# A change to a kernel

A Trainium2 kernel in raw Bass. Each change is traced through the code before it is run; then its result is given, and at the end why.

## The inputs

From the reference program:

~~~python
D_MODEL = 1024
BATCH = 1
SEQ = 256
DEPTH = 2
GRID_W = 64
CTX_LEN = 256
EPS = 1e-6
N_BRANCH = 4
BRANCH_W = 512
POOL_GROUPS = 4
POOL_GC = BRANCH_W // POOL_GROUPS
POOL_WINDOWS = (2, 4, 8, 16)
DIFF_HEADS = 4
DIFF_DH = 64
DIFF_DV = BRANCH_W // DIFF_HEADS
DIFF_QBLOCK = 128
ROPE_BASE = 10000.0
SGU_GROUPS = 4
SGU_GC = BRANCH_W // SGU_GROUPS
SGU_CHUNK = 128
NA_HEADS = 8
NA_DH = BRANCH_W // NA_HEADS
NA_WIN_R = 8
NA_WIN_C = 16
N_EXPERTS = 16
EC_CAPACITY = 2
D_EXPERT = 1024
COL_SIZES = (
    DIFF_HEADS * 2 * DIFF_DH,
    BRANCH_W,
    BRANCH_W,
    BRANCH_W,
    DIFF_HEADS * 2 * DIFF_DH,
    BRANCH_W,
    BRANCH_W,
    BRANCH_W,
    BRANCH_W,
    N_BRANCH * D_MODEL,
)
KV_COLS = sum(COL_SIZES[:4])
IN_COLS = sum(COL_SIZES)
kernel_name = "hybrid_gated_branch_dit_block"
_drawn_inputs = setup_inputs
def setup_inputs(seed: int = 0) -> dict:
    key = jax.random.key(seed)
    ks = jax.random.split(key, 24)
    nrm = lambda k, shape, s: jax.random.normal(k, shape, jnp.float32) * s
    D, L, E, F = D_MODEL, DEPTH, N_EXPERTS, D_EXPERT
    return {
        'x': nrm(ks[0], (BATCH, SEQ, D), 1.0),
        'c': nrm(ks[1], (BATCH, D), 1.0),
        'ctx': nrm(ks[2], (BATCH, CTX_LEN, D), 1.0),
        'c_ctx': nrm(ks[3], (D,), 1.0),
        'w_mod': nrm(ks[4], (L, D, 6 * D), 0.5 * D ** -0.5),
        'b_mod': nrm(ks[5], (L, 6 * D), 0.02),
        'norm1_g': 1.0 + nrm(ks[6], (L, D), 0.02),
        'norm2_g': 1.0 + nrm(ks[7], (L, D), 0.02),
        'w_in': nrm(ks[8], (L, D, IN_COLS), D ** -0.5),
        'pool_w': nrm(ks[9], (L, POOL_GROUPS, POOL_GC, POOL_GC), POOL_GC ** -0.5),
        'pool_scale': 1.0 + nrm(ks[10], (L, BRANCH_W), 0.1),
        'diff_lambda': nrm(ks[11], (L, 4, DIFF_DH), 0.1),
        'diff_subln_g': 1.0 + nrm(ks[12], (L, DIFF_DV), 0.02),
        'sgu_norm_g': 1.0 + nrm(ks[13], (L, BRANCH_W), 0.02),
        'sgu_w': nrm(ks[14], (L, SGU_GROUPS, SGU_CHUNK, SGU_CHUNK), SGU_CHUNK ** -0.5),
        'sgu_b': 1.0 + nrm(ks[15], (L, SGU_GROUPS, SGU_CHUNK), 0.1),
        'na_rpb': nrm(ks[16], (L, NA_HEADS, 2 * NA_WIN_R - 1, 2 * NA_WIN_C - 1), 0.1),
        'w_br': nrm(ks[17], (L, N_BRANCH, BRANCH_W, D), BRANCH_W ** -0.5),
        'w_out': nrm(ks[18], (L, D, D), D ** -0.5),
        'router_w': nrm(ks[19], (L, D, E), D ** -0.5),
        'moe_w1': nrm(ks[20], (L, E, D, F), D ** -0.5),
        'moe_w3': nrm(ks[21], (L, E, D, F), D ** -0.5),
        'moe_w2': nrm(ks[22], (L, E, F, D), F ** -0.5),
        'final_g': 1.0 + nrm(ks[23], (D,), 0.02),
    }
def setup_inputs(seed=0):
    import zlib
    import numpy as np
    out = dict(_drawn_inputs(seed))
    spreads = {}
    factors = {'norm1_g': 5.33,
     'norm2_g': 5.848,
     'diff_lambda': 3.451,
     'diff_subln_g': 8.0,
     'sgu_norm_g': 8.0,
     'sgu_b': 3.22,
     'na_rpb': 8.0,
     'final_g': 2.908}
    for name, (base, spread) in spreads.items():
        noise = np.random.default_rng([zlib.crc32(name.encode()), seed]).standard_normal(out[name].shape)
        drawn = base * np.exp(spread * noise) if base else spread * noise
        out[name] = __import__('jax').numpy.asarray(drawn.astype(out[name].dtype))
    for name, factor in factors.items():
        out[name] = (out[name] * factor).astype(out[name].dtype)
    return out
~~~

## The kernel

This version passes the check below. Parts that the changes do not touch are left out, as marked.

~~~python
import math
from contextlib import ExitStack
import numpy as np
import concourse.bass as bass
from concourse import mybir
D = 1024
T = 256
L = 2
GRID_W = 64
NBR = 4
E = 16
CAP = 2 * T // E
# ... lines 13 to 16 left out
KD = D // 128
MQ = 256
PQ = D // MQ
NEG = -1.0e30
NSLOT = 6
ESLOT = 12
EXTRA = NSLOT // 2
GROUPS = [("su", "f", 3584), ("sv", "t", 4096), ("pz", "f", 3072), ("dk", "f", 0), ("dv", "t", 512),
# ... lines 25 to 32 left out
C_ID, C_FLIP, C_PERM = 0, 128, 256
C_COS, C_SIN = 384, 640
C_TRI, C_ONE = 896, 1024
C_IOTA, C_MASK = 1152, 1184
C_SELC, C_SELR, C_SELY = 1248, 1250, 1506
# ... lines 38 to 44 stand in the diff
S_ALL = S_B + 4 * KD * L
def shape_constants():
    c = np.zeros((128, C_ALL), np.float32)
    p = np.arange(128)
    c[:, C_ID:C_ID + 128] = np.eye(128)
# ... lines 50 to 78 left out
        self.sem, self.per_layer = sem, per_layer
    def at(self, layer, count):
        return self.sem, sum(self.per_layer[:layer]) + count
# ... lines 82 to 159 left out
def unit_events(u):
    mods = [("mod", m) for m in u["mod"]]
    events = [("gates", 0)] + mods[:-1] + [("gates", 1)] + mods[-1:] + [("proj", None)]
    n, k, order = len(u["att"]), len(events), []
# ... lines 164 to 167 left out
def paired(v, k):
    return v.rearrange("t (j p r) -> t j r p", p=128, r=2)[:, k // 2, k % 2, :]
def build(nc, A, out):
# ... lines 171 to 173 left out
    AX = mybir.AxisListType
    ds = bass.ds
    ctx = ExitStack()
    with ctx:
        def sb(name, shape, dt=f32, where=ctx):
            return where.enter_context(nc.sbuf_tensor(name, shape, dt))
        def signal(name, *per_layer):
            return Signal(ctx.enter_context(nc.semaphore(name)), list(per_layer))
        def counter(name):
            return ctx.enter_context(nc.semaphore(name))
# ... lines 184 to 190 left out
        cst = sb("cst", [128, C_ALL])
        par = sb("par", [128, P_ALL])
        stay = sb("stay", [128, S_ALL])
        bm = sb("bm", [6 * PQ, L, MQ])
        work = sb("work", [128, 9, 512])
        small = sb("small", [128, 256])
        cond = sb("cond", [128, KD, 32])
# ... lines 198 to 204 stand in the diff
        msk = sb("msk", [128, 2, 2 * E])
        place = sb("place", [128, 2, 2, E])
        with ExitStack() as mixers:
            wr = sb("wr", [128, 2, 2, 1024], f32r, mixers)
            hTr = sb("hTr", [128, 2, KD, 2 * T], f32r, mixers)
        with ExitStack() as moe:
            e_wr = sb("e_wr", [128, 2, 2048], f32, moe)
            e_h = sb("e_h", [128, 4, 2048], f32, moe)
        PS = ctx.enter_context(nc.psum_tensor("PS", [128, 8, 512], f32))
# ... lines 214 to 229 left out
        mT = [x_flat[:, :].rearrange("p (k t) -> p k t", k=KD), x_flat[:, 2 * D:].rearrange("p (k t) -> p k t", k=KD)]
        g1b = unit_of(6).rearrange("p (a b) -> p a b", a=2)
# ... lines 232 to 237 stand in the diff
        xspace = [ring[:, 2 * e:2 * e + 2, :].rearrange("p a b -> p (a b)") for e in range(EXTRA)]
        xsT = unit_of(6)[:, 0:1024].rearrange("p (a b) -> p a b", a=KD)
        hid = unit_of(6)[:, 1024:2048]
        sil = unit_of(7)[:, 1024:2048]
        toks = sil
# ... lines 243 to 251 left out
        ident = cst[:, C_ID:C_ID + 128]
        cosT, sinT = cst[:, C_COS:C_COS + T], cst[:, C_SIN:C_SIN + T]
        iota1 = cst[:, C_IOTA:C_IOTA + CAP]
        ss, ms, rstd = small[:, 0:4], small[:, 4:8], small[:, 8:12]
# ... lines 256 to 266 left out
        rmx, rsum, rinv = small[:, 128:132], small[:, 132:136], small[:, 136:140]
        p_t = work[:, 0:4, :].rearrange("p (a b) c -> p a b c", a=2)
        at = work[:, 4:6, :]
        on = work[:, 6, :]
        sgt = work[:, 7:9, :]
        mix_tmp = lambda c: unit_of(7)[:, 1024 + 512 * (c % 2):1536 + 512 * (c % 2)]
        NT = [2 * streams(l) for l in range(L)]
        norms = [(0, 0, 2), (0, 1, streams(0)), (1, 0, 2), (1, 1, streams(1)), (2, 0, 1)]
        loaded = [counter(f"slot_loaded{i}") for i in range(NSLOT)]
        e_loaded = [counter(f"expert_loaded{i}") for i in range(ESLOT)]
        e_freed = [counter(f"expert_freed{i}") for i in range(ESLOT)]
# ... lines 278 to 281 left out
        par_loaded = counter("par_loaded")
# ... lines 283 to 290 left out
        mod_sum = signal("mod_sum", *MS)
# ... lines 292 to 298 stand in the diff
        NN = [2 * n for _, _, n in norms]
# ... lines 300 to 315 stand in the diff
        w_act = signal("w_act", *[n["act"] for _, n in WU])
        w_dve = signal("w_dve", *[n["dve"] for _, n in WU])
# ... lines 318 to 354 left out
        x_back = counter("x_back")
# ... lines 356 to 364 stand in the diff
        affT_made = signal("affT_made", 1, 1)
# ... lines 366 to 432 left out
        def mod_of(l, n):
# ... lines 434 to 436 left out
                n -= MOD0
# ... lines 438 to 452 stand in the diff
            n = {"act": 0, "dve": 0}
# ... lines 454 to 458 left out
        def _(sync):
# ... lines 460 to 465 left out
            def load_items(lo, hi):
                for n in range(lo, hi):
                    kind, l, idx, _ = items[n]
# ... lines 469 to 480 left out
                    elif idx < NW:
                        _, form, c = GROUPS[idx // 4]
# ... lines 483 to 539 left out
        def _(pe):
            def mm(o, a, b, first, last):
                return nc.tensor.matmul(o, a, b, start=first, stop=last)
# ... lines 543 to 546 left out
            def three(o, wh, wl, ah, al, first, last, weights_move):
                if weights_move:
                    mm(o, ah, wh, first, False)
                    mm(o, ah, wl, False, False)
                    return mm(o, al, wh, False, last)
                mm(o, wh, ah, first, False)
                mm(o, wh, al, False, False)
                return mm(o, wl, ah, False, last)
            bc = [0, 0]
            def mod_post(l, n):
# ... lines 557 to 559 left out
                if part % 3 == 2:
                    for s in range(streams(ml) if part == 2 else 1):
# ... lines 562 to 567 left out
                        mm(PS[:, bc[l] % 2, 0:MQ], pick, modp[:, n % 2, :], True, True).then_inc(gate_bc.sem, 1)
# ... lines 569 to 577 left out
            def mod_chunk(l, n, half_):
# ... lines 579 to 581 left out
                if half_ == 0:
# ... lines 583 to 586 left out
                    if l == 0 and n == MOD0:
                        pe.wait_ge(*mod_ready.at(0, 1))
                    if n == (MOD0 if l == 0 else 0) + len(mod_steps(l)[0]):
                        pe.wait_ge(*mod_ready.at(l, 3 if l == 0 else 1))
# ... lines 591 to 600 left out
                    i.then_inc(mod_sum.sem, 1)
                    return
# ... lines 603 to 617 stand in the diff
            for n in range(MOD0):
                mod_chunk(0, n, 0)
                mod_chunk(0, n, 1)
# ... lines 621 to 633 stand in the diff
                    if bank in held:
                        o = held[bank]
                        pe.wait_ge(*own(o, w_act, w_dve).at(l, o["nth"]))
                for u in units:
# ... lines 638 to 659 left out
                    if u["kind"] == "w":
                        q = u["q"]
# ... lines 662 to 668 stand in the diff
                        i.then_inc(chunk_sum.sem, 1)
                    elif u["kind"] == "rope":
# ... lines 671 to 673 left out
                        for c in range(2):
                            i = mm(bank[:, c * T:(c + 1) * T], cst[:, C_PERM:C_PERM + 128],
                                   region[u["name"]][:, 2 * u["pair"] + c, 0:T], True, True)
                        i.then_inc(aux_sum.sem, 1)
                    elif u["kind"] == "pool":
                        g = u["g"]
                        pe.wait_ge(*pooled.at(l, g + 1))
                        mm(bank[:, 0:tok], par[:, P_POOLW + g * 128:P_POOLW + (g + 1) * 128],
                           region["pz"][:, g, 0:tok], True, True).then_inc(aux_sum.sem, 1)
                    else:
                        g = u["g"]
                        pe.wait_ge(par_loaded, 16 * (l + 1))
# ... lines 686 to 797 left out
                for s in range(7):
                    pe.sem_inc(e_freed[s], 1)
# ... lines 800 to 826 left out
                for m in range(2, NT[l]):
                    output(KD - 2, m)
# ... lines 829 to 853 stand in the diff
                                            aff[:, j, 0:NS, :].rearrange("p a b -> p (a b)"), ident)
                i.then_inc(affT_made.sem, 1)
                pe.wait_ge(*mask_ready.at(l, 1))
                for j in range(2):
                    i = nc.tensor.transpose(PS[:, 2, j * 32:j * 32 + NS * E], afR[0:NS * E, 0, j * 128:(j + 1) * 128],
                                            cst[0:NS * E, C_ID:C_ID + NS * E])
# ... lines 860 to 866 left out
                W = G * CAP
                def when(sig, n, k, i):
                    sem, val = sig.at(l, k)
                    pe.wait_ge(sem, i * n + val)
                def gather(i):
                    when(sel_ready, NS, NS, i)
                    for h in range(2):
                        for j in range(2):
                            for s in range(NS):
                                m = 2 * s + j
                                ins = nc.tensor.matmul(PS[s * W:(s + 1) * W, 6 + h, :], selp[:, m * W:(m + 1) * W],
                                                       xn[:, m, h * 512:(h + 1) * 512], start=(j == 0), stop=(j == 1),
                                                       tile_position=(0, s * W))
                        ins.then_inc(gathered.sem, 1)
                def turn_tokens(i):
                    for bk, copied in enumerate((tok_act, tok_dve)):
                        when(copied, 1, 1, i)
                        for k4 in range(4):
                            ins = nc.tensor.transpose(PS[:, 2 + bk, k4 * 128:(k4 + 1) * 128],
                                                      paired(toks, 4 * bk + k4), ident)
                        ins.then_inc(xs_made.sem, 1)
                def turn_weights(i):
                    when(selg_ready, NS, NS, i)
                    for m in range(NT[l]):
                        ins = nc.tensor.transpose(PS[:, 6, m * 128:(m + 1) * 128], selg[:, m, :], ident)
                    ins.then_inc(combT_made.sem, 1)
                def turn_hidden(i):
                    when(hid_ready, 2, 2, i)
                    for bk in range(2):
                        for k4 in range(4):
                            k = 4 * bk + k4
                            ins = nc.tensor.transpose(PS[:, bk, k4 * 128:(k4 + 1) * 128],
                                                      paired(hid, k), ident)
                        ins.then_inc(hidT_made.sem, 1)
                def expert(i, first, w):
# ... lines 902 to 904 left out
                    for j in range(4):
# ... lines 906 to 911 left out
                        for kk in range(2):
                            k = 2 * j + kk
                            for h in range(2):
                                for g in range(G):
                                    extra, s, _ = e_place(n + g, first)
                                    space = espace[s] if extra is None else xspace[extra]
                                    ins = nc.tensor.matmul(
# ... lines 919 to 921 left out
                                    if kk == 1 and h == 1 and not (j == 3 and g == G - 1):
                                        ins.then_inc(e_freed[s] if extra is None else extra_used, 1)
                        n += G
                    ins.then_inc(done_.sem, 1)
                    when(done_, 1, 1, i)
                    pe.sem_inc(e_freed[e_place(n - 1, first)[1]], 1)
# ... lines 928 to 936 left out
                def pack(i, first, last):
# ... lines 938 to 942 left out
                    if not first:
                        when(comb_x, 2 * NT[l], 2 * NT[l], i - 1)
# ... lines 945 to 949 left out
                    turn_weights(i)
# ... lines 951 to 956 stand in the diff
                with pe.Fori(1, NP[l] - 1) as i:
                    pack(i, False, False)
                pack(NP[l] - 1, False, True)
                combine(NP[l] - 1)
                pe.wait_ge(*comb_x.at(l, 2 * NT[l] * NP[l]))
        @block.scalar
        def _(act):
# ... lines 964 to 967 left out
            def high(l, j):
# ... lines 969 to 971 left out
                act.wait_ge(loaded[slot], 16 * (use + 1))
# ... lines 973 to 1009 stand in the diff
                    part_high(t)
                part_high(len(pairs) - 1)
            act.wait_ge(x_loaded, 32)
            for l in range(L):
                NS = streams(l)
                tok = NS * T
# ... lines 1016 to 1024 stand in the diff
                n_aux = 0
                for u in units:
# ... lines 1027 to 1032 left out
                    if u["kind"] == "pool":
                        g = u["g"]
                        act.wait_ge(*aux_sum.at(l, n_aux))
                        nc.scalar.activation(region["pz"][:, g, 0:tok], bank[:, 0:tok], ACT.Copy,
                                             scale=par[:, P_PSC + g:P_PSC + g + 1]).then_inc(w_act.sem, 1)
# ... lines 1038 to 1050 left out
                    elif u["name"] == "dq":
                        nc.scalar.activation(o, bank[:, 0:w], ACT.Copy, scale=0.125).then_inc(w_act.sem, 1)
                    else:
                        nc.scalar.activation(o, bank[:, 0:w], ACT.Copy).then_inc(w_act.sem, 1)
                blocks, nb = BL[l], NB[l]
                tr, tr_n = TU[l]
                def attention(i_):
                    for u in tr:
                        if u["slot"] == i_ and u["kind"] == "o":
                            kind, s, qt, _ = blocks[4 * u["g"]]
# ... lines 1061 to 1069 left out
                    if i_ < nb:
# ... lines 1071 to 1076 left out
                        for a in range(2):
                            ins = nc.scalar.activation(p_t[:, i_ % 2, a, 0:nk], PS[:, a, 0:nk], ACT.Exp,
                                                       bias=nmx[:, i_ % 2, a:a + 1],
                                                       accum_out=rs[:, i_ % 2, a:a + 1])
# ... lines 1081 to 1113 left out
                def projection_high(n):
# ... lines 1115 to 1120 left out
                    nc.scalar.activation(wbr[:, n % 2, 0, :], ring[:, slot, 0:512], ACT.Copy).then_inc(wbr_hi.sem, 1)
# ... lines 1122 to 1144 left out
                for k in range(KD):
# ... lines 1146 to 1149 left out
                    nc.scalar.activation(hTr[:, 0, k, 0:tok], mT[l][:, k, :], ACT.Copy, scale=0.5).then_inc(m_hi.sem, 1)
                if l == 0:
                    act.wait_ge(*m_lo.at(l, KD))
                    act.dma_start(x[:, 0:2, :], A["x"].rearrange("o (m p) d -> p (o m) d", p=128)).then_inc(x_back, 16)
# ... lines 1154 to 1167 stand in the diff
                def token_copy(i):
                    when(gathered, 2, 1, i)
                    nc.scalar.activation(toks[:, 0:512], PS[:, 6, :], ACT.Copy).then_inc(tok_act.sem, 1)
                def pack(i, last):
                    when(h1_sum, 1, 1, i)
                    for h in range(2):
                        nc.scalar.activation(sil[:, h * 512:(h + 1) * 512], PS[:, h, :], ACT.Silu)\
# ... lines 1175 to 1182 left out
                    nc.scalar.activation(combT[:, 0:NT[l], :].rearrange("p a b -> p (a b)"), PS[:, 6, 0:NT[l] * 128],
                                         ACT.Copy).then_inc(combT_ready.sem, 1)
# ... lines 1185 to 1190 left out
        def _(pool):
            steps = [0]
            def step(ins):
                steps[0] += 1
                ins.then_inc(pool_step, 1)
                pool.wait_ge(pool_step, steps[0])
# ... lines 1197 to 1208 left out
            def norm_roots(nn, n_streams):
                for s in range(n_streams):
                    pool.wait_ge(*sq_done.at(nn, 2 * s + 2))
                    c = slice(2 * s, 2 * s + 2)
                    inverse_root(ss[:, c], ms[:, c], rstd[:, c], 2, 1.0 / D, rstd_done.sem)
            pool.memset(cond[:, :, :], 0.0).then_inc(cond_ready, 1)
            pool.memset(half, -0.5).then_inc(half_ready, 1)
            pool.wait_ge(half_ready, 1)
            for l in range(L):
# ... lines 1218 to 1224 stand in the diff
                    pool.wait_ge(*mod_ready.at(0, 1))
                load_bias(l)
# ... lines 1227 to 1235 left out
                for g, w in enumerate(POOL_W):
# ... lines 1237 to 1248 left out
                    for e in range(2):
                        cnt = cst[:, C_CNT + g * 16 + 8 * e:C_CNT + g * 16 + 8 * e + 8].unsqueeze(1).broadcast_to([128, NS, 8])
                        o = e * (T - 8)
                        step(pool.tensor_tensor(nxt[:, 0:NS, o:o + 8], cur[:, 0:NS, c0 + o:c0 + o + 8], cnt, ALU.mult))
                    pool.tensor_tensor(z, nxt[:, 0:NS, 0:T], z, ALU.subtract).then_inc(pooled.sem, 1)
# ... lines 1254 to 1256 left out
                pool.tensor_tensor(tb, tb, cst[:, C_MASK:C_MASK + GRID_W].unsqueeze(1).broadcast_to([128, 48, GRID_W]),
                                   ALU.add).then_inc(bias_masked.sem, 1)
# ... lines 1259 to 1264 stand in the diff
        def _(dve):
            steps = [0]
            def step(ins):
                steps[0] += 1
                ins.then_inc(dve_step, 1)
                dve.wait_ge(dve_step, steps[0])
            def low(l, j):
                if j >= NC_ALL:
                    return
                slot, _ = item_at["chunk", l, j]
                dve.wait_ge(*w_hi.at(l, j + 1))
                nc.vector.tensor_tensor(wr[:, j % 2, 1, :], ring[:, slot, :], wr[:, j % 2, 0, :].bitcast(f32),
                                        ALU.subtract).then_inc(w_lo.sem, 1)
# ... lines 1278 to 1280 left out
            def mod_columns(l, ml, norm, sec):
# ... lines 1282 to 1284 left out
                shift, scale = (stay[:, b:b + KD].unsqueeze(1).broadcast_to([128, 2, KD])
                                for b in (S_B + KD * (4 * ml + 2 * norm), S_B + KD * (4 * ml + 2 * norm + 1)))
                step(nc.vector.scalar_tensor_tensor(out=modA[:, norm, :, :], in0=cols[:, 1, :, :], scalar=1.0, in1=scale,
                                                    op0=ALU.add, op1=ALU.add))
                for s in range(2):
                    step(nc.vector.tensor_tensor(modA[:, norm, s, :], modA[:, norm, s, :], stay[:, g0:g0 + KD], ALU.mult))
                nc.vector.tensor_tensor(modB[:, norm, :, :], cols[:, 0, :, :], shift, ALU.add).then_inc(mod_ready.sem, 1)
            def normalise(nn, s):
                dve.wait_ge(*rstd_done.at(nn, s + 1))
# ... lines 1294 to 1319 stand in the diff
                        part_low(t - 2)
                    part_low(t - 1)
                part_low(len(pairs) - 1)
# ... lines 1323 to 1330 left out
            for l in range(L):
                NS = streams(l)
                tok = NS * T
                lam_init = 0.8 - 0.6 * math.exp(-0.3 * l)
                if l:
                    normalise(2 * l, 0)
# ... lines 1337 to 1346 stand in the diff
                nc.vector.reduce_sum(lam[:, 0:2], lt, axis=AX.X).then_inc(lam_prod.sem, 1)
                dve.wait_ge(*lam_exp.at(l, 1))
                step(nc.vector.tensor_tensor(lam[:, 4:5], lam[:, 3:4], lam[:, 2:3], ALU.subtract))
                step(nc.vector.tensor_scalar(lam[:, 5:6], lam[:, 4:5], -lam_init, None, ALU.add))
                nc.vector.tensor_scalar(subg, par[:, P_SUBG:P_SUBG + 1], 1.0 - lam_init, None, ALU.mult)\
# ... lines 1352 to 1355 left out
                for u in units:
# ... lines 1357 to 1359 left out
                    if u.get("by") == "dve":
                        bank = PS[:, u["bank"], :]
                        if u["kind"] == "rope":
                            dve.wait_ge(*aux_sum.at(l, n_aux))
                            two = region[u["name"]][:, 2 * u["pair"]:2 * u["pair"] + 2, 0:T]
                            turned = work[:, 4, :].rearrange("p (a b) -> p a b", a=2)
# ... lines 1366 to 1368 left out
                            nc.vector.tensor_tensor(two, two, turned, ALU.add).then_inc(w_dve.sem, 1)
                            dve.wait_ge(*w_dve.at(l, u["nth"]))
                        elif u["kind"] == "f":
# ... lines 1372 to 1380 left out
                            nc.vector.tensor_tensor(u_, u_, t_, ALU.mult).then_inc(w_dve.sem, 1)
# ... lines 1382 to 1483 left out
                def projection_low(n):
                    if n >= NM:
                        return
                    slot, _ = item_at["br", l, n]
# ... lines 1488 to 1496 left out
                for u in MERGE[l]:
# ... lines 1498 to 1503 left out
                    for (what, arg), after in zip(events, events[1:] + [(None, None)]):
# ... lines 1505 to 1508 left out
                        elif what == "proj":
# ... lines 1510 to 1520 left out
                            if first:
                                dve.sem_inc(merged.sem, 1)
# ... lines 1523 to 1537 left out
                        branch_low(4 + n - HALF)
                for k in range(EARLY, KD):
# ... lines 1540 to 1548 stand in the diff
                    xs_ = x[:, m, h * 512:(h + 1) * 512]
                    nc.vector.tensor_tensor(xs_, xs_, mix_tmp(c), ALU.add).then_inc(mix_x.sem, 1)
                for c in range(2 * NT[l]):
                    dve.wait_ge(*mix_sum.at(l, c + 1))
                    if c >= 2:
# ... lines 1554 to 1567 stand in the diff
                for m in range(NT[l]):
                    ins = nc.vector.tensor_scalar(aff[:, m % 2, m // 2, :], rex[:, m, :], rinv[:, m:m + 1], None, ALU.mult)
                ins.then_inc(aff_ready.sem, 1)
                step(nc.vector.memset(selg[:, :, :], 0.0))
                RE = NS * E
                dve.wait_ge(*affT_made.at(l, 1))
                step(nc.vector.tensor_copy(afT[0:RE, :], PS[0:RE, 1, 0:T]))
# ... lines 1575 to 1587 left out
                nc.vector.tensor_tensor(place[:, :, 0:NS, :].rearrange("p j s e -> p j (s e)"),
                                        PS[:, 3, 0:64].rearrange("p (j e) -> p j e", j=2)[:, :, 0:RE],
                                        msk[:, :, 0:RE], ALU.mult).then_inc(place_ready.sem, 1)
                dve.wait_ge(*place_ready.at(l, 1))
                def when(sig, n, k, i):
                    sem, val = sig.at(l, k)
# ... lines 1594 to 1674 left out
    pairs = lambda v: np.ascontiguousarray(v.reshape(PQ, 128, 2).transpose(1, 0, 2).reshape(128, KD))
    wide = lambda v: np.broadcast_to(v.reshape(1, -1), (128, v.size))
    par = np.zeros((L, 128, P_ALL), np.float32)
# ... lines 1678 to 1696 left out
    d.update(par=par, stay=stay, cst=shape_constants(), final_g=np.ascontiguousarray(wide(a["final_g"])))
# ... lines 1698 to 1709 left out
~~~

## The check

Each version is built for the chip and then run in the instruction-level simulator with its race detector on. The run must end, and the outputs must be finite and agree with the reference within bounds. A version can fail by a data race, a semaphore race, a deadlock, NaN or inf, wrong values, a read of memory that it has not written, or a refusal by the build. The simulator fills memory that was never written with NaN and refuses most reads of bytes that still belong to an earlier tile. The race detector takes semaphore waits and drains, with what follows from them, as order. Queue order serves between TensorE's matmuls and transposes, except in the row-tile case below; on another engine it does not order a compute instruction's write after an earlier compute instruction's read, whatever the distance. It also counts as data races, when nothing orders them, two engines on one PSUM bank and 32-partition quadrant, reads included; two matmuls from different row tiles of one tiling mode into one bank and quadrant; and two Pool instructions in which different Q7 cores both read or both write the same 16 partitions, the cores being counted from each operand's start partition. A wait on an engine's compute instruction covers its earlier compute instructions. Most reads of SBUF or PSUM bytes last written under another tensor's name are refused, padding included.

## Change 1, to the kernel above

~~~diff
--- before.py
+++ after.py
@@ -38,7 +38,6 @@
 C_CNT = 1634
 C_ALL = C_CNT + 4 * 16
 P_POOLW, P_SGUW, P_RW, P_SGUB, P_LAM = 0, 512, 1024, 1152, 1664
-RW_COLS = KD * E + 128 - E
 P_PSC, P_SUBG, P_SGUG = 1920, 1924, 1925
 P_ALL = 1929
 S_N1, S_N2, S_C, S_B = 0, 16, 32, 48
@@ -198,7 +197,9 @@
         modp = sb("modp", [128, 2, MQ])
         modA = sb("modA", [128, 2, 2, KD])
         modB = sb("modB", [128, 2, 2, KD])
-        rwr = sb("rwr", [128, 2, RW_COLS], f32r)
+        rwm = sb("rwm", [128, 2, KD, E])
+        rconst = sb("rconst", [128, 2, E])
+        lgt = sb("lgt", [128, 4, E])
         selp = sb("selp", [128, 256])
         rex = sb("rex", [128, 4, E])
         aff = sb("aff", [128, 2, 2, E])
@@ -232,6 +233,7 @@
         htmp = unit_of(6).rearrange("p (a b) -> p a b", a=4)
         g2r = unit_of(7)[:, 0:D]
         xn = work[:, 0:8, :].rearrange("p (m a) b -> p m (a b)", m=4)
+        xT = work[:, 0:8, :].rearrange("p (m a) b -> p m (a b)", m=4)
         sq_junk = nab_all[:, 2048:3072]
         espace = [arena[:, 0, :], arena[:, 1, :], arena[:, 2, :], arena[:, 3, :], nab_all[:, 0:2048],
                   arena[:, 4, :], arena[:, 5, :], e_wr[:, 0, :], e_wr[:, 1, :], e_h[:, 0, :], e_h[:, 1, :], e_h[:, 2, :]]
@@ -292,7 +294,7 @@
         mod_part = signal("mod_part", *MS)
         mod_cols = signal("mod_cols", 3, 1)
         mod_ready = signal("mod_ready", 3, 1)
-        MODULATED = [(0, 1), (0, 2), (0, 3), (1, 1)]
+        MODULATED = [(0, 1), (0, 3), (0, 2), (1, 1)]
         NGB = [PQ * streams(l) + PQ for l in range(L)]
         gate_bc = signal("gate_bc", *NGB)
         gate_rows = signal("gate_rows", *NGB)
@@ -300,16 +302,15 @@
         sq_done = signal("sq_done", *NN)
         rstd_done = signal("rstd_done", *[n for _, _, n in norms])
         xn_ready = signal("xn_ready", *NN)
-        xt_ready = signal("xt_ready", *[4 * n for _, _, n in norms[:4]])
-        tmp_act = signal("tmp_act", *[2 * n for _, _, n in norms[:4]])
-        tmp_dve = signal("tmp_dve", *[2 * n for _, _, n in norms[:4]])
-        h_hi = signal("h_hi", *[4 * n for _, _, n in norms[:4]])
-        h_lo = signal("h_lo", *[4 * n for _, _, n in norms[:4]])
+        xt_ready = signal("xt_ready", 8, 8)
+        tmp_act = signal("tmp_act", 4, 4)
+        tmp_dve = signal("tmp_dve", 4, 4)
+        h_hi = signal("h_hi", 8, 8)
+        h_lo = signal("h_lo", 8, 8)
         w_hi = signal("w_hi", NC_ALL, NC_ALL)
         w_lo = signal("w_lo", NC_ALL, NC_ALL)
         chunk_sum = signal("chunk_sum", NC_ALL, NC_ALL)
-        rw_hi = signal("rw_hi", 1, 1)
-        rw_lo = signal("rw_lo", 1, 1)
+        rw_scaled = signal("rw_scaled", 1, 1)
         WU = [w_units(l) for l in range(L)]
         aux_sum = signal("aux_sum", *[sum(u["kind"] in AUX for u in us) for us, _ in WU])
         tile_sum = signal("tile_sum", *[max(u.get("sums", 0) for u in us) for us, _ in WU])
@@ -356,9 +357,13 @@
         mix_sum = signal("mix_sum", *[2 * n for n in NT])
         mix_gated = signal("mix_gated", *[2 * n for n in NT])
         mix_x = signal("mix_x", *[2 * n for n in NT])
-        logitsT = signal("logitsT", 1, 1)
-        logits_copied = signal("logits_copied", 1, 1)
-        logits = signal("logits", 1, 1)
+        turned_x = signal("turned_x", *[2 * n for n in NT])
+        turned_act = signal("turned_act", *[n - 1 for n in NT])
+        turned_dve = signal("turned_dve", *[n + 1 for n in NT])
+        shift_logits = signal("shift_logits", 1, 1)
+        shift_copied = signal("shift_copied", 1, 1)
+        logits = signal("logits", *NT)
+        logits_ready = signal("logits_ready", *NT)
         r_max = signal("r_max", 1, 1)
         r_exp = signal("r_exp", *NT)
         aff_ready = signal("aff_ready", 1, 1)
@@ -438,15 +443,17 @@
             first, second = mod_steps(l)
             return (first + second)[n]
         block = ctx.enter_context(nc.Block())
-        def tr_banks(nn, n_streams):
-            if nn == 0:
+        def tr_banks(l):
+            if l == 0:
                 return [(s, kp) for s in range(2) for kp in range(4)]
-            return [(s, kp) for kp in range(4) for s in range(n_streams)]
-        def mod_pairs(nn, n_streams):
-            order = tr_banks(nn, n_streams)
-            return [(s, kp, order.index((s, kp))) for kp in range(4) for s in range(n_streams)]
+            return [(s, kp) for kp in range(4) for s in range(2)]
+        def mod_pairs(l):
+            order = tr_banks(l)
+            return [(s, kp, order.index((s, kp))) for kp in range(4) for s in range(2)]
         def mod_bank(l, n):
             return 5 + n % 2 if l == 0 and n < MOD0 else 7
+        def pool_adds(l):
+            return 2 * NT[l] - 4
         def own(u, a, d):
             return a if u["by"] == "act" else d
         def last_of(units, name, kind):
@@ -603,15 +610,14 @@
                 nc.tensor.matmul(o[0:2, :], cst[0:6 * PQ, C_ID + q:C_ID + q + 1].broadcast_to([6 * PQ, 2]), bm[:, ml, :],
                                  start=False, stop=True, tile_position=(0, 0), skip_group_check=True)\
                     .then_inc(mod_sum.sem, 1)
-            def transposes(nn, banks):
+            def transposes(l, banks):
                 for s, kp in banks:
-                    pe.wait_ge(*xn_ready.at(nn, 2 * s + 2))
+                    pe.wait_ge(*xn_ready.at(2 * l, 2 * s + 2))
                     for kk in range(2):
                         for j in range(2):
                             k = 2 * kp + kk
-                            row = xn[:, 2 * s + j, :]
                             i = nc.tensor.transpose(PS[:, 4 * s + kp, kk * T + j * 128:kk * T + (j + 1) * 128],
-                                                    paired(row, k) if nn % 2 else row[:, k * 128:(k + 1) * 128], ident)
+                                                    xn[:, 2 * s + j, k * 128:(k + 1) * 128], ident)
                     i.then_inc(xt_ready.sem, 1)
             pe.wait_ge(consts_loaded, 48)
             pe.wait_ge(cond_ready, 2)
@@ -621,13 +627,13 @@
                 if n:
                     mod_post(0, n - 1)
                 if n == MOD0 - 2:
-                    transposes(0, tr_banks(0, 2)[0:4])
+                    transposes(0, tr_banks(0)[0:4])
             mod_post(0, MOD0 - 1)
             pe.wait_ge(*mod_ready.at(0, 1))
             for l in range(L):
                 NS = streams(l)
                 tok = NS * T
-                transposes(2 * l, tr_banks(2 * l, 2)[4 if l == 0 else 0:])
+                transposes(l, tr_banks(l)[4 if l == 0 else 0:])
                 units, counts = WU[l]
                 held = {}
                 def free(bank):
@@ -662,7 +668,7 @@
                         pe.wait_ge(*w_lo.at(l, q + 1))
                         for k in range(KD):
                             if q == 0 and k % 2 == 0:
-                                pe.wait_ge(*h_lo.at(2 * l, k + 2))
+                                pe.wait_ge(*h_lo.at(l, k + 2))
                             i = three(bank[:, 0:u["tokens"]], wr[:, q % 2, 0, k * 128:(k + 1) * 128],
                                       wr[:, q % 2, 1, k * 128:(k + 1) * 128], hTr[:, 0, k, 0:u["tokens"]],
                                       hTr[:, 1, k, 0:u["tokens"]], k == 0, k == KD - 1, False)
@@ -829,25 +835,39 @@
                     output(KD - 1, m)
                 pe.wait_ge(*mix_sum.at(l, 2 * NT[l]))
                 pe.sem_inc(chunk_sum.sem, 2)
-                for s in (7, 8):
+                for s in range(7, ESLOT):
                     pe.sem_inc(e_freed[s], 1)
-                pe.wait_ge(*mix_x.at(l, 2 * NT[l]))
-                transposes(2 * l + 1, tr_banks(2 * l + 1, NS))
-                pe.wait_ge(*rw_lo.at(l, 1))
-                for k in range(KD):
-                    if k % 2 == 0:
-                        pe.wait_ge(*h_lo.at(2 * l + 1, NS * (k // 2 + 1)))
-                    i = three(PS[:, 0, 0:tok], rwr[:, 0, k * E:k * E + 128], rwr[:, 1, k * E:k * E + 128],
-                              hTr[:, 0, k, 0:tok], hTr[:, 1, k, 0:tok], k == 0, k == KD - 1, False)
-                i.then_inc(logitsT.sem, 1)
-                pe.wait_ge(*logitsT.at(l, 1))
-                for s in (9, 10, 11):
-                    pe.sem_inc(e_freed[s], 1)
-                pe.wait_ge(*logits_copied.at(l, 1))
-                for m in range(NT[l]):
-                    i = nc.tensor.transpose(PS[:, 4, m * E:(m + 1) * E], work[0:E, 8, m * 128:(m + 1) * 128],
-                                            cst[0:E, C_ID:C_ID + E])
-                i.then_inc(logits.sem, 1)
+                def turn_rows(m):
+                    pe.wait_ge(*mix_x.at(l, 2 * m + 2))
+                    for k in range(KD):
+                        i = nc.tensor.transpose(PS[:, 2 * m + k // 4, k % 4 * 128:(k % 4 + 1) * 128],
+                                                paired(x[:, m, :], k), ident)
+                        if k % 4 == 3:
+                            i.then_inc(turned_x.sem, 1)
+                def row_logits(m):
+                    if m < NT[l] - 1:
+                        pe.wait_ge(*turned_act.at(l, m + 1))
+                        pe.wait_ge(*turned_dve.at(l, m + 1))
+                    else:
+                        pe.wait_ge(*turned_dve.at(l, NT[l] + 1))
+                    for k in range(KD):
+                        i = mm(PS[:, 0, m * E:(m + 1) * E], xT[:, m, k * 128:(k + 1) * 128], rwm[:, m // 2, k, :],
+                               k == 0, k == KD - 1)
+                    i.then_inc(logits.sem, 1)
+                rw = par[:, P_RW:P_RW + KD * E].rearrange("p (k e) -> p k e", k=KD)
+                pe.wait_ge(par_loaded, 16 * (l + 1))
+                pe.wait_ge(*rw_scaled.at(l, 1))
+                turn_rows(0)
+                pe.wait_ge(*turned_act.at(l, 1))
+                for s in range(NS):
+                    for k in range(KD):
+                        i = mm(PS[:, 0, 256 + s * E:256 + (s + 1) * E], modB[:, 1, s, k:k + 1].broadcast_to([128, 128]),
+                               rw[:, k, :], k == 0, k == KD - 1)
+                i.then_inc(shift_logits.sem, 1)
+                for m in range(1, NT[l]):
+                    turn_rows(m)
+                    row_logits(m - 1)
+                row_logits(NT[l] - 1)
                 pe.wait_ge(*aff_ready.at(l, 1))
                 for j in range(2):
                     i = nc.tensor.transpose(PS[0:NS * E, 1, j * 128:(j + 1) * 128],
@@ -951,6 +971,7 @@
                     when(hidT_act, 1, 1, i)
                     when(hidT_dve, 1, 1, i)
                     expert(i, first, 2)
+                pe.wait_ge(*xn_ready.at(2 * l + 1, NT[l]))
                 gather(0)
                 turn_tokens(0)
                 pack(0, True, False)
@@ -973,37 +994,39 @@
                 if j >= 2:
                     act.wait_ge(*chunk_sum.at(l, j - 1))
                 nc.scalar.activation(wr[:, j % 2, 0, :], ring[:, slot, :], ACT.Copy).then_inc(w_hi.sem, 1)
+            def square(nn, m, written):
+                if written is not None:
+                    sig, layer, before = written
+                    act.wait_ge(*sig.at(layer, before + 2 * m + 2))
+                nc.scalar.activation(sil if nn % 2 == 0 else sq_junk, x[:, m, :], ACT.Square, accum_out=ss[:, m:m + 1])\
+                    .then_inc(sq_done.sem, 1)
+                act.wait_ge(*sq_done.at(nn, m + 1))
             def squares(nn, n_streams, written=None):
                 for m in range(2 * n_streams):
-                    if written is not None:
-                        sig, layer, before = written
-                        act.wait_ge(*sig.at(layer, before + 2 * m + 2))
-                    nc.scalar.activation(sil if nn % 2 == 0 else sq_junk, x[:, m, :], ACT.Square, accum_out=ss[:, m:m + 1])\
-                        .then_inc(sq_done.sem, 1)
-                    act.wait_ge(*sq_done.at(nn, m + 1))
-            def modulate(nn, norm, n_streams):
-                act.wait_ge(*mod_ready.at(*MODULATED[nn]))
-                pairs = mod_pairs(nn, n_streams)
+                    square(nn, m, written)
+            def modulate(l):
+                act.wait_ge(*mod_ready.at(*MODULATED[l]))
+                pairs = mod_pairs(l)
                 def part_high(t):
                     if t % 2:
-                        act.wait_ge(*tmp_dve.at(nn, t // 2 + 1))
+                        act.wait_ge(*tmp_dve.at(l, t // 2 + 1))
                     else:
-                        act.wait_ge(*tmp_act.at(nn, t // 2 + 1))
+                        act.wait_ge(*tmp_act.at(l, t // 2 + 1))
                     s, kp, _ = pairs[t]
                     nc.scalar.activation(hTr[:, 0, 2 * kp:2 * kp + 2, s * T:(s + 1) * T],
                                          htmp[:, t % 4, :].rearrange("p (k t) -> p k t", k=2), ACT.Copy)\
                         .then_inc(h_hi.sem, 1)
                 for t in range(0, len(pairs), 2):
                     s, kp, turned = pairs[t]
-                    act.wait_ge(*xt_ready.at(nn, turned + 1))
+                    act.wait_ge(*xt_ready.at(l, turned + 1))
                     if t >= 4:
-                        act.wait_ge(*h_lo.at(nn, t - 3))
+                        act.wait_ge(*h_lo.at(l, t - 3))
                     for kk in range(2):
                         k = 2 * kp + kk
                         ins = nc.scalar.activation(htmp[:, t % 4, kk * T:(kk + 1) * T],
                                                    PS[:, 4 * s + kp, kk * T:(kk + 1) * T],
-                                                   ACT.Identity, bias=modB[:, norm, s, k:k + 1],
-                                                   scale=modA[:, norm, s, k:k + 1])
+                                                   ACT.Identity, bias=modB[:, 0, s, k:k + 1],
+                                                   scale=modA[:, 0, s, k:k + 1])
                     ins.then_inc(tmp_act.sem, 1)
                     if t:
                         part_high(t - 1)
@@ -1016,9 +1039,7 @@
                 squares(2 * l, 2, (comb_x, l - 1, 2 * NT[l - 1] * (NP[l - 1] - 1)) if l else None)
                 high(l, 0)
                 high(l, 1)
-                modulate(2 * l, 0, 2)
-                act.wait_ge(par_loaded, 16 * (l + 1))
-                nc.scalar.activation(rwr[:, 0, :], par[:, P_RW:P_RW + RW_COLS], ACT.Copy).then_inc(rw_hi.sem, 1)
+                modulate(l)
                 act.wait_ge(*lam_prod.at(l, 1))
                 nc.scalar.activation(lam[:, 2:4], lam[:, 0:2], ACT.Exp).then_inc(lam_exp.sem, 1)
                 units, counts = WU[l]
@@ -1154,14 +1175,25 @@
                     act.dma_start(x[:, 2:4, :], A["ctx"].rearrange("o (m p) d -> p (o m) d", p=128)).then_inc(x_back, 16)
                 for k in range(2, KD):
                     high(l, NW + NM + k)
-                squares(2 * l + 1, NS, (mix_x, l, 0))
-                modulate(2 * l + 1, 1, NS)
-                act.wait_ge(*logitsT.at(l, 1))
-                nc.scalar.activation(work[0:E, 8, 0:tok], PS[0:E, 0, 0:tok], ACT.Copy).then_inc(logits_copied.sem, 1)
+                def turned_copy(m):
+                    act.wait_ge(*turned_x.at(l, 2 * m + 1))
+                    nc.scalar.activation(xT[:, m, 0:512], PS[:, 2 * m, :], ACT.Copy).then_inc(turned_act.sem, 1)
+                for m in range(NT[l]):
+                    square(2 * l + 1, m, (mix_x, l, 0))
+                    if m:
+                        turned_copy(m - 1)
+                act.wait_ge(*shift_logits.at(l, 1))
+                nc.scalar.activation(rconst[:, 0:NS, :], PS[:, 0, 256:256 + NS * E].rearrange("p (s e) -> p s e", e=E),
+                                     ACT.Copy).then_inc(shift_copied.sem, 1)
                 act.wait_ge(*r_max.at(l, 1))
                 for m in range(NT[l]):
-                    nc.scalar.activation(rex[:, m, :], PS[:, 4, m * E:(m + 1) * E], ACT.Exp, bias=rmx[:, m:m + 1],
+                    nc.scalar.activation(rex[:, m, :], lgt[:, m, :], ACT.Exp, bias=rmx[:, m:m + 1],
                                          accum_out=rsum[:, m:m + 1]).then_inc(r_exp.sem, 1)
+                act.wait_ge(*logits.at(l, NT[l]))
+                act.wait_ge(*rstd_done.at(2 * l + 1, NS))
+                for m in range(NT[l]):
+                    nc.scalar.activation(xn[:, m, :], x[:, m, :], ACT.Copy, scale=rstd[:, m:m + 1])\
+                        .then_inc(xn_ready.sem, 1)
                 def when(sig, n, k, i):
                     sem, val = sig.at(l, k)
                     act.wait_ge(sem, i * n + val)
@@ -1218,7 +1250,7 @@
                 NS = streams(l)
                 tok = NS * T
                 if l:
-                    pool.wait_ge(*logits.at(l - 1, 1))
+                    pool.wait_ge(*logits.at(l - 1, NT[l - 1]))
                 pool.dma_start(par[:, :], A["par"][l]).then_inc(par_loaded, 16)
                 norm_roots(2 * l, 2)
                 if l == 0:
@@ -1259,6 +1291,11 @@
                 for g in range(NG[l] // 2):
                     pool.wait_ge(*o_ss.at(l, g + 1))
                     inverse_root(oss[:, 0:4], oms, orstd, 4, 1.0 / 128, o_rstd.sem)
+                for c in range(pool_adds(l)):
+                    m, h = c // 2, c % 2
+                    pool.wait_ge(*mix_gated.at(l, c + 1))
+                    xs_ = x[:, m, h * 512:(h + 1) * 512]
+                    pool.tensor_tensor(xs_, xs_, mix_tmp(c), ALU.add).then_inc(mix_x.sem, 1)
                 norm_roots(2 * l + 1, NS)
             norm_roots(4, 1)
         @block.vector
@@ -1294,26 +1331,26 @@
                 for m in range(2 * s, 2 * s + 2):
                     nc.vector.tensor_scalar(xn[:, m, :], x[:, m, :], rstd[:, m:m + 1], None, ALU.mult)\
                         .then_inc(xn_ready.sem, 1)
-            def modulate(nn, norm, n_streams):
-                dve.wait_ge(*mod_ready.at(*MODULATED[nn]))
-                pairs = mod_pairs(nn, n_streams)
+            def modulate(l):
+                dve.wait_ge(*mod_ready.at(*MODULATED[l]))
+                pairs = mod_pairs(l)
                 def part_low(t):
                     s, kp, _ = pairs[t]
-                    dve.wait_ge(*h_hi.at(nn, t + 1))
+                    dve.wait_ge(*h_hi.at(l, t + 1))
                     nc.vector.tensor_tensor(hTr[:, 1, 2 * kp:2 * kp + 2, s * T:(s + 1) * T],
                                             htmp[:, t % 4, :].rearrange("p (k t) -> p k t", k=2),
                                             hTr[:, 0, 2 * kp:2 * kp + 2, s * T:(s + 1) * T].bitcast(f32),
                                             ALU.subtract).then_inc(h_lo.sem, 1)
                 for t in range(1, len(pairs), 2):
                     s, kp, turned = pairs[t]
-                    dve.wait_ge(*xt_ready.at(nn, turned + 1))
+                    dve.wait_ge(*xt_ready.at(l, turned + 1))
                     if t >= 4:
-                        dve.wait_ge(*h_lo.at(nn, t - 3))
+                        dve.wait_ge(*h_lo.at(l, t - 3))
                     for kk in range(2):
                         k = 2 * kp + kk
                         ins = nc.vector.tensor_scalar(htmp[:, t % 4, kk * T:(kk + 1) * T],
                                                       PS[:, 4 * s + kp, kk * T:(kk + 1) * T],
-                                                      modA[:, norm, s, k:k + 1], modB[:, norm, s, k:k + 1],
+                                                      modA[:, 0, s, k:k + 1], modB[:, 0, s, k:k + 1],
                                                       ALU.mult, ALU.add)
                     ins.then_inc(tmp_dve.sem, 1)
                     if t > 1:
@@ -1337,10 +1374,8 @@
                     normalise(2 * l, 1)
                 low(l, 0)
                 low(l, 1)
-                modulate(2 * l, 0, 2)
-                dve.wait_ge(*rw_hi.at(l, 1))
-                nc.vector.tensor_tensor(rwr[:, 1, :], par[:, P_RW:P_RW + RW_COLS], rwr[:, 0, :].bitcast(f32), ALU.subtract)\
-                    .then_inc(rw_lo.sem, 1)
+                modulate(l)
+                dve.wait_ge(par_loaded, 16 * (l + 1))
                 lp = par[:, P_LAM:P_LAM + 256].rearrange("p (a b c) -> p a b c", a=2, b=2)
                 lt = modp[:, 0, 0:128].rearrange("p (a c) -> p a c", a=2)
                 step(nc.vector.tensor_tensor(lt, lp[:, :, 0, :], lp[:, :, 1, :], ALU.mult))
@@ -1540,9 +1575,19 @@
                     merged_low(k)
                 for k in range(2, KD):
                     low(l, NW + NM + k)
+                dve.wait_ge(*mod_ready.at(*MODULATED[2 + l]))
+                rw = par[:, P_RW:P_RW + KD * E].rearrange("p (k e) -> p k e", k=KD)
+                for s in range(NS):
+                    ins = nc.vector.tensor_tensor(rwm[:, s, :, :], rw, modA[:, 1, s, :].unsqueeze(2).broadcast_to([128, KD, E]),
+                                                  ALU.mult)
+                ins.then_inc(rw_scaled.sem, 1)
                 dve.wait_ge(*gate_rows.at(l, NGB[l]))
                 if l == 0:
                     dve.wait_ge(x_back, 32)
+                def turned_copy(m, h):
+                    dve.wait_ge(*turned_x.at(l, 2 * m + h + 1))
+                    nc.vector.tensor_copy(xT[:, m, h * 512:(h + 1) * 512], PS[:, 2 * m + h, :])\
+                        .then_inc(turned_dve.sem, 1)
                 def residual(c):
                     m, h = c // 2, c % 2
                     dve.wait_ge(*mix_gated.at(l, c + 1))
@@ -1554,14 +1599,21 @@
                         dve.wait_ge(*mix_x.at(l, c - 1))
                     nc.vector.tensor_tensor(mix_tmp(c), PS[:, c, :], g1b[:, c // 4, (c % 2) * 512:(c % 2 + 1) * 512],
                                             ALU.mult).then_inc(mix_gated.sem, 1)
-                    if c:
+                    if c > pool_adds(l):
                         residual(c - 1)
                 residual(2 * NT[l] - 1)
-                for s in range(NS):
-                    normalise(2 * l + 1, s)
-                modulate(2 * l + 1, 1, NS)
-                dve.wait_ge(*logits.at(l, 1))
-                nc.vector.reduce_max(rmx[:, 0:NT[l]], PS[:, 4, 0:NT[l] * E].rearrange("p (m e) -> p m e", e=E), axis=AX.X,
+                for m in range(NT[l]):
+                    turned_copy(m, 1)
+                turned_copy(NT[l] - 1, 0)
+                dve.wait_ge(*shift_copied.at(l, 1))
+                dve.wait_ge(*rstd_done.at(2 * l + 1, NS))
+                for m in range(NT[l]):
+                    dve.wait_ge(*logits.at(l, m + 1))
+                    nc.vector.scalar_tensor_tensor(out=lgt[:, m, :], in0=PS[:, 0, m * E:(m + 1) * E],
+                                                   scalar=rstd[:, m:m + 1], in1=rconst[:, m // 2, :], op0=ALU.mult,
+                                                   op1=ALU.add).then_inc(logits_ready.sem, 1)
+                dve.wait_ge(*logits_ready.at(l, NT[l]))
+                nc.vector.reduce_max(rmx[:, 0:NT[l]], lgt[:, 0:NT[l], :], axis=AX.X,
                                      negate=True).then_inc(r_max.sem, 1)
                 dve.wait_ge(*r_exp.at(l, NT[l]))
                 step(nc.vector.reciprocal(rinv[:, 0:NT[l]], rsum[:, 0:NT[l]]))
~~~

### Trace

1. Hunks in order.
 - Constants: `RW_COLS` goes.
 - Buffers: `rwr` goes; `rwm` [128,2,8,16], `rconst` [128,2,16] and `lgt` [128,4,16] come. `xT` is a view of `work[:, 0:8, :]`, the same bytes as `xn`.
 - `MODULATED` swaps entries 1 and 2.
 - Signals: `xt_ready`, `tmp_*` and `h_*` now serve norm 0 only. `rw_hi`, `rw_lo`, `logitsT`, `logits_copied` go. `rw_scaled`, `turned_x`, `turned_act`, `turned_dve`, `shift_logits`, `shift_copied`, `logits` (NT), `logits_ready` come.
 - Helpers: `tr_banks(l)`, `mod_pairs(l)`, `pool_adds(l)`.
 - PE: `turn_rows` (banks 2m, 2m+1), `row_logits` (bank 0, columns 16m on), shift matmuls (bank 0, columns 256 on), early `e_freed` 7 to 11, and an `xn_ready` wait before `gather(0)`.
 - ACT: `square` split out, `turned_copy`, the `rconst` copy, the exp from `lgt`, and `xn` scaling.
 - Pool: `logits` wait at NT, and residual adds.
 - DVE: `rwm`, `turned_copy`, fewer residuals, and `lgt` by `scalar_tensor_tensor`.

2. Space and leftover names. Removed: `rwr` at 2·240·4 = 1920 bytes per partition. Added: 1024 + 128 + 256 = 1408. SBUF shrinks. Router columns are `KD * E` = 128, and `P_RW` = 1024 to `P_SGUB` = 1152 is 128 wide, so `rw` fits exactly.

3. Does the `MODULATED` swap still name the right event? `modulate(l)` takes index l: layer 0 gives (0,1), layer 1 gives (0,3), the norm-0 columns of layer 1. DVE takes `MODULATED[2 + l]`: (0,2) and (1,1), the norm-1 columns. These are the four old pairings under a new index. Closed.

4. Are the Pool adds and DVE residuals each done once? NT is 4 for layer 0, so `pool_adds` = 4; Pool adds c = 0..3. DVE with `if c > pool_adds(l)` runs residual(4) at c = 5, then 5 and 6, then residual(7) after the loop. For NT = 2, `pool_adds` = 0 and residuals 0..3 run on DVE.
 Can `mix_x` be met by different increments? At c = 5 DVE waits `mix_x` ≥ 4, which only Pool's four adds can supply, and residual(4) is issued after that wait. At c = 6 the wait is 5, supplied by residual(4). The sequence is ordered.
 The scratch `mix_tmp(c)` is rewritten only after `mix_x` ≥ c−1, which covers add c−2. Pool operands are all SBUF and start at partition 0. The `x_back` wait on DVE precedes every `mix_gated`, so Pool's writes to `x` follow the DMA. Closed.

5. `rwm` and the shift operand. DVE waited `par_loaded` earlier in the layer and waits `mod_ready`, then `rw_scaled` goes up on the second multiply (layer 0). PE waits `rw_scaled`, so `modA` and `modB` norm-1 values are visible to it, the `modB` write being the very instruction that increments `mod_ready`. The `paired(x[:, m, :], k)` order matches the channel order the old odd-norm transposes used. Pool replaces `par` only after `logits` at NT, and a wait on PE's instruction covers its earlier ones, so the reads of `rw` are over. Closed.

6. `xT` bytes. ACT writes half 0 for m = 0..NT−2, DVE half 1 for all m and half 0 for the last. For NT = 4 that is `turned_act` 3 and `turned_dve` 5. `row_logits(0)` waits act 1 and dve 1; `row_logits(2)` act 3, dve 3; `row_logits(3)` dve 5, and DVE's fifth copy is exactly half 0 of row 3. All 1024 columns of each row are written before use. ACT writes `xn` over these bytes only after `logits` ≥ NT. Closed.

7. Does the chain hang? PE order is turn(0), shift, turn(1), row(0), turn(2), row(1), turn(3), row(2), row(3).
 - turn(0) needs `mix_x` 2, then shift needs `turned_act` 1, which ACT gives after square(1) with `mix_x` 4. Residuals never wait for PE's new work.
 - row(0) needs `turned_dve` 1, DVE's first copy after the residuals, needing `turned_x` 2 from turn(0).
 - DVE's copy of row 3 needs `turned_x` 8; turn(3) is issued after row(1), which needs only `turned_dve` 2.
 - ACT's copy of row 2 needs `turned_x` 5, from turn(2). `shift_copied` then reaches DVE.
 No cycle appears. Closed.

8. PSUM banks of the transposes. `turn_rows(m)` writes banks 2m and 2m+1 after `mix_x` 2m+2, which follows DVE's read of those banks for `mix_gated`. Bank 0's transposed row is read by ACT before `turned_act` 1, which the shift matmuls wait for. At that point bank 0 is clear of other engines.

9. What else uses bank 0 afterwards? Three parties do:
 - PE shift sums at `PS[:, 0, 256 + s * E:...]`, and row logits at `PS[:, 0, m * E:(m + 1) * E]`;
 - ACT: `nc.scalar.activation(rconst[:, 0:NS, :], PS[:, 0, 256:256 + NS * E]...)`;
 - DVE: `in0=PS[:, 0, m * E:(m + 1) * E]`.
 Accumulation is sound: the groups follow one another, and a start flag clears bits, not finished data. The question is whether ACT's read is ordered with PE's writes.

10. ACT's `rconst` copy waits only `shift_logits`, and stands on ACT's queue after `turned_copy(2)`. Its completion raises `shift_copied`. Who waits on `shift_copied`? Only DVE, with `dve.wait_ge(*shift_copied.at(l, 1))`, and that stands after all five DVE `turned_copy` instructions. PE's `row_logits(2)` waits `turned_act` 3, raised by the instruction just before the `rconst` copy, and `turned_dve` 3. `row_logits(3)` waits `turned_dve` 5, raised before DVE's `shift_copied` wait. So neither wait follows from the ACT read, and nothing makes the ACT read wait for `row_logits(2)` or (3). All of these cover 128 partitions of bank 0, hence the same quadrants. Disjoint columns do not help: the Trainium skill's PSUM page says a different address in the same bank and quadrant still collides, and asks for semaphores by bank and quadrant.

11. The DVE reads repeat the fault. For m = 0 DVE waits `logits` 1 only and reads columns 0 to 15 of bank 0. PE may then be on `row_logits(1)`, (2) or (3), whose waits name turned copies only. DVE's extra waits on `shift_copied` and `rstd_done` may in practice delay it, but neither follows from `row_logits(3)`, directly or through another engine; no order results. Only the m = 3 read, after `logits` 4, is safe.

12. Layer 1 (NT = 2) also: ACT's copy follows `turned_copy(0)`, while `row_logits(0)` waits `turned_act` 1 and `turned_dve` 1 and `row_logits(1)` waits `turned_dve` 3. The pair is again unordered.

13. Remaining places. The early `e_freed` for slots 7 to 11 follows `mix_sum` at 2·NT, and the new router path uses neither `hTr` nor `wr`. `gather(0)` waits `xn_ready` at NT, which ACT's NT scalings supply. The exp reads `lgt` after `r_max`, itself after `logits_ready` NT. Nothing there fails.

14. Weighing: values, counts and space hold, and no hang is found. The unordered ACT and DVE reads of bank 0 against PE's later `row_logits` writes exist whatever the timing, since no wait joins them, and the check counts two engines on one bank and quadrant as a data race. First met is layer 0's `rconst` copy or first `lgt` read against `row_logits`. The forecast is a data race on PSUM bank 0.

Verdict before the run: it fails with a data race (chance of passing: 6 in 100).

### Result

The version failed with a data race.

~~~text
PsumBankConflict: PSUM bank conflict (core 0): Activation READ(PS) and the earlier PE WRITE(PS) both use PSUM bank 0, partitions 0-31, and nothing orders them: the earlier instruction is PE instruction #2904 and engine Activation is only synchronized with PE instructions through #2892.
Prior Instruction I-4730 :  PE Matmult out=[dt.float32@PS_set+16:[[4096, 128], [1, 16]]] in=[dt.float32@rwm_set+112:[[256, 128], [1, 16]], dt.float32@work_set+1920:[[4608, 128], [1, 128]]] start_tensor_calc=False stop_tensor_calc=True tile_size=(128, 128) tile_position=(0, 0)  update:S[logits]++1
Current Instruction I-9974 : ACT Activation wait:S[shift_logits]>=1 out=[dt.float32@rconst_set:[[32, 128], [1, 32]]] in=[dt.float32@PS_set+256:[[4096, 128], [1, 32]], 0, 1, 0] func=ActivationFunctionType.Copy  update:S[shift_copied]++1
~~~

## Trying a fix

Step 10 found it, at another row: PE #2904 (I-4730, `PS_set+16`) closes `row_logits(1)`; ACT I-9974, the `rconst` copy, waits only `shift_logits` and is synchronized through #2892. Step 11's `lgt` reads share the slip. Both engines must follow bank 0's last row; every PSUM bank holds a turned row.

~~~diff
--- before.py
+++ after.py
@@ -1184,4 +1184,5 @@
                         turned_copy(m - 1)
                 act.wait_ge(*shift_logits.at(l, 1))
+                act.wait_ge(*logits.at(l, NT[l]))
                 nc.scalar.activation(rconst[:, 0:NS, :], PS[:, 0, 256:256 + NS * E].rearrange("p (s e) -> p s e", e=E),
                                      ACT.Copy).then_inc(shift_copied.sem, 1)
@@ -1609,5 +1610,5 @@
                 dve.wait_ge(*rstd_done.at(2 * l + 1, NS))
                 for m in range(NT[l]):
-                    dve.wait_ge(*logits.at(l, m + 1))
+                    dve.wait_ge(*logits.at(l, NT[l]))
                     nc.vector.scalar_tensor_tensor(out=lgt[:, m, :], in0=PS[:, 0, m * E:(m + 1) * E],
                                                    scalar=rstd[:, m:m + 1], in1=rconst[:, m // 2, :], op0=ALU.mult,
~~~

After `logits` at NT, PE has no write of bank 0 left until `aff_ready`, which follows the ACT copy and the DVE reads; `shift_copied` orders those two against each other. The last row needs only turned copies that both queues hold before the new waits, so no cycle forms. Counts and space stay as they were. The remaining risk is a second fault in left-out lines, or in the `work` bytes, hidden by the first. Chance of passing: 86 in 100.

The patched version passed the check.

The run confirms the cure: both reads follow the last `row_logits` (not run on a chip). With ACT's wait, `shift_copied` already orders DVE, so the DVE edit adds nothing and was not tested alone. The `rconst` copy and early `lgt` reads no longer overlap later row sums. "every PSUM bank holds a turned row" is false in layer 1: banks 0 to 3 only. "must follow" is too strong: sums in a bank already copied out also separate them.

## Why change 1 failed

The rule comes from the check's terms and the PSUM page: two engines conflict by bank and quadrant. Before the change, ACT's copy of bank 0 waited `logitsT` and DVE's read of the logits in bank 4 waited `logits`, each raised by the last PE write there.

A run on a chip could go wrong where the accesses overlap: the page reports `PSUM_COLLISION` and wrong data for a ScalarE read against a TensorE write (this kernel not run on a chip).

The trace in hindsight. The forecast was right. Step 10 decided it, finding no wait between the ACT copy and later row sums; it listed `row_logits(2)` and (3) but missed `row_logits(1)`, the pair reported.

Step 7 is false in "which needs only `turned_dve` 2": `row_logits(1)` also waits `turned_act` 2; no cycle results.

Step 11 is false in "PE may then be on `row_logits(1)`". DVE's `turned_copy(3, 1)` has waited `turned_x` 8, raised by `turn_rows(3)`, which PE issues after `row_logits(1)`. Only (2) and (3) remain open. That second fault, not run to a message, is absent from the patched version, where DVE waits `logits` NT first.

The first result confirms the ACT read; the layer 1 pair of step 12 was not reached in it. The patched version orders that pair as well.

To carry over. When small results are packed into different columns of one PSUM bank, check for every read by another engine that waits, directly or through one another, order it before or after every matmul into that bank and quadrant, not just after the matmul it consumes.
